# A change to a kernel

A Trainium2 kernel in raw Bass. Each change is traced through the code before it is run; then its result is given, and at the end why.

## The inputs

From the reference program:

~~~python
D_MODEL = 1024
BATCH = 1
SEQ = 512
DEPTH = 2
D_FF = 2816
EPS = 1e-6
FOURIER_GROUPS = 8
FOURIER_GROUP_DIM = 128
FOURIER_WIDTH = FOURIER_GROUPS * FOURIER_GROUP_DIM
DIL_PAIRS = ((128, 1), (512, 4), (2048, 16))
DIL_HEADS_PER_GROUP = 2
DIL_HEAD_DIM = 64
DIL_HEADS = DIL_HEADS_PER_GROUP * len(DIL_PAIRS)
DIL_WIDTH = DIL_HEADS * DIL_HEAD_DIM
DIL_OUT_WIDTH = DIL_HEADS_PER_GROUP * DIL_HEAD_DIM
DIFF_HEADS = 4
DIFF_HEAD_DIM = 64
DIFF_QK_WIDTH = DIFF_HEADS * 2 * DIFF_HEAD_DIM
DIFF_V_DIM = 2 * DIFF_HEAD_DIM
DIFF_V_WIDTH = DIFF_HEADS * DIFF_V_DIM
SUBLN_EPS = 1e-5
Q_BLOCK = 128
IN_WIDTH = FOURIER_WIDTH + 3 * DIL_WIDTH + 2 * DIFF_QK_WIDTH + DIFF_V_WIDTH
N_BRANCHES = 3
NUM_BUCKETS = 32
MAX_DISTANCE = 1024
N_BIAS_HEADS = DIL_HEADS + DIFF_HEADS
NEG_INF = -1e30
DEPTH_2 = 1
MEM_LEN = 256
ATTN_HEADS = 8
ATTN_KV_HEADS = 2
ATTN_HEAD_DIM = 64
ATTN_GROUP = ATTN_HEADS // ATTN_KV_HEADS
WINDOW = 128
ATTN_BLOCK = 128
ROPE_THETA = 10000.0
DN_HEADS = 4
def setup_inputs(seed=0):
    out = dict(first_inputs(seed))
    for name, value in second_inputs(seed + 1).items():
        if name != "x":
            out[name + "_2"] = value
    return out
def setup_inputs(seed=0):
    import zlib
    import numpy as np
    out = dict(_drawn_inputs(seed))
    spreads = {}
    factors = {'b_gate': 7.071,
     'g_dn_out_2': 4.432,
     'attn_sink_2': 8.0,
     'g_mix_post_2': 3.453,
     'g_cross_pre_2': 4.494,
     'g_mem_2': 2.917,
     'g_cross_post_2': 13.168,
     'g_ffn_pre_2': 11.047,
     'g_ffn_post_2': 22.847}
    for name, (base, spread) in spreads.items():
        noise = np.random.default_rng([zlib.crc32(name.encode()), seed]).standard_normal(out[name].shape)
        drawn = base * np.exp(spread * noise) if base else spread * noise
        out[name] = __import__('jax').numpy.asarray(drawn.astype(out[name].dtype))
    for name, factor in factors.items():
        out[name] = (out[name] * factor).astype(out[name].dtype)
    return out
~~~

## The kernel

This version passes the check below. Parts that the changes do not touch are left out, as marked.

~~~python
from contextlib import ExitStack, contextmanager
import numpy as np
import concourse.bass as bass
from concourse import mybir
F32 = mybir.dt.float32
F32R = mybir.dt.float32r
I32 = mybir.dt.int32
ALU = mybir.AluOpType
ACT = mybir.ActivationFunctionType
AX = mybir.AxisListType
ds = bass.ds
P = 128
S = 512
D = 1024
KT = D // P
# ... lines 16 to 18 left out
def tile(t, k, n=S):
    if isinstance(k, int):
        return t[:, k, 0:n]
    return t[:, ds(k, 1), 0:n].rearrange("p o n -> p (o n)")
class Count:
# ... lines 24 to 28 left out
    def now(self, key):
        value = self.n.get(key, self.first.get(key, 0))
        for reg, per in self.loops:
            if per.get(key, 0):
                value = reg * per[key] + value
        return value
    def up(self, key, by=1):
        self.n[key] = self.n.get(key, self.first.get(key, 0)) + by
        return by
    def next(self, key, by=1):
        self.up(key, by)
        return self.now(key)
    def take(self, key):
        value = self.now(key)
        self.up(key)
        return value
    @contextmanager
    def loop(self, eng, n, per):
        start = dict(self.n)
        if self.loops and self.carrier:
            eng.sem_inc(self.carrier, 1)
        with eng.Fori(0, n) as i:
            self.loops.append((i, per))
            yield i
            self.loops.pop()
        got = {k: v - start.get(k, self.first.get(k, 0)) for k, v in self.n.items()}
        got = {k: v for k, v in got.items() if v}
        assert got == {k: v for k, v in per.items() if v}, ("a loop's counts are", got, per)
        for k, v in got.items():
            self.n[k] += (n - 1) * v
LAYER_COLS = {"g_mix": 0, "g_ffn2": 8, "g_next": 16, "b_gate": 24, "subln": 48, "neg_lam": 49, "one_less": 50, "lam_init": 51, "g_square": 52}
LC = 60
TAIL = {n: 2 * LC + 8 * i for i, n in enumerate(
# ... lines 62 to 149 left out
def weight_jobs(w):
    k, m = w.shape
    out = np.zeros((m // P, P, KT * P), np.float32)
    out[:, :, :k] = w.reshape(k // P, P, m // P, P).transpose(2, 1, 0, 3).reshape(m // P, P, k)
    return out
# ... lines 155 to 162 left out
def build(nc, jobs, x_in, small_in, mem_in, pos_in, rel_in, lam_in, dft_in, hot_in, eye_in,
          window_in, chunk_in, swap_in, rows8_in, out):
    NJ = jobs.shape[0]
    with ExitStack() as ctx:
        def sb(name, shape, dt=F32):
            return ctx.enter_context(nc.sbuf_tensor(name, shape, dt))
        def sem(name):
            return ctx.enter_context(nc.semaphore(name))
        raw = sb("raw", [P, 2, KT * P])
        w_hi = sb("w_hi", [P, 2, KT * P], F32R)
        w_lo = sb("w_lo", [P, 2, KT * P], F32R)
        x = sb("x", [P, KT, S])
        u_hi = sb("u_hi", [P, KT, S], F32R)
        u_lo = sb("u_lo", [P, KT, S], F32R)
        m_hi = sb("m_hi", [P, KT, S], F32R)
        m_lo = sb("m_lo", [P, KT, S], F32R)
        T = sb("T", [P, 8, S])
        gr, sg, ur, hf, xsq, acc, std = (T[:, i] for i in range(7))
        rs = sb("rs", [P, S])
        ones = sb("ones", [P, P])
        pt = sb("pt", [P, 30, S])
        tab = sb("tab", [P, BIAS_COLS])
        eye = sb("eye", [P, P])
        stats = sb("stats", [P, 416])
        rs_mem = sb("rs_mem", [P, 256])
# ... lines 188 to 193 left out
        eps = sb("eps", [P, 3])
        ps = [ctx.enter_context(nc.psum_tensor(f"ps{i}", [P, S], F32)) for i in range(8)]
        x_in_part = [sem(f"x_in_part{i}") for i in range(4)]
        raw_full = [sem(f"raw_full{i}") for i in range(2)]
        hi_done = [sem(f"hi_done{i}") for i in range(2)]
        job_half = [sem(f"job_half{i}") for i in range(2)]
        lo_done = [sem(f"lo_done{i}") for i in range(2)]
        job_done = [sem(f"job_done{i}") for i in range(2)]
        evac = [sem(f"evac{i}") for i in range(2)]
        names = """loaded setup_in mixer_in mem_loaded tile_squared par_ready vec_ready vec_stored tab_full
            silu_done h_done m_hi_done m_ready square_done acc_step u_hi_done u_ready stat_done std_done
            dve_step act_step out_done z_full z_act folded middle_full middle_copied pq_full q_copied y_done vt_full vt_done sc_full sc_free
            max_done exp_done prob_done tr_full tr_copied pv_full pv_copied ut_full ut_copied
            rows_full rows_copied mixw_exp mixw_done shares_stored shares_in oT_done total_done
# ... lines 208 to 214 stand in the diff
         max_done, exp_done, prob_done, tr_full, tr_copied, pv_full, pv_copied, ut_full, ut_copied,
         rows_full, rows_copied, mixw_exp, mixw_done, shares_stored, shares_in, oT_done, total_done,
# ... lines 217 to 226 stand in the diff
        AJOB = {**JOB, "raw0": 16, "raw1": 16, "slot0": 1, "slot1": 1, "half0": 1, "half1": 1}
        flat = pt[:, :, :].rearrange("p a n -> p (a n)")
        ident = eye[:, 0:P]
        QB, KB, VB, QC, KC, VC = 8, 11, 14, 17, 21, 25
# ... lines 231 to 263 left out
        pos_i = tabt[:, 6].bitcast(I32)
        window = tabt[:, 7, 0:3 * P]
        swap = tabt[:, 8, 0:P]
        ktok = tabt[:, 0:4]
# ... lines 268 to 273 stand in the diff
        eg = stats[:, 160:192].rearrange("p (c r) -> p c r", c=4)
        decay_ends = [[stats[:, 224 + 8 * d + 16 * i:232 + 8 * d + 16 * i] for i in range(2)] for d in range(2)]
        LANE = [[T[:, i] for i in range(7)], [pt[:, i] for i in range(6)] + [pt[:, 23]]]
        chunk_terms = (chunk_terms0, chunk_terms1)
        chunk_mm, chunk_dve, chunk_act = (chunk_mm0, chunk_mm1), (chunk_dve0, chunk_dve1), (chunk_act0, chunk_act1)
        turned, turn_copied = (turned0, turned1), (turn_copied0, turn_copied1)
        rows_in, decay_done = (rows_in0, rows_in1), (decay_done0, decay_done1)
# ... lines 281 to 289 left out
        SOLVE, STATE, OUTPUT = 14, 15, 16
        X_DONE = 3 * KT
        def inverse_sums(u):
            return stats[:, 56 + 2 * (u % 3):58 + 2 * (u % 3)]
# ... lines 294 to 299 stand in the diff
                    yield d, i // STAGES, i % STAGES
        def memory_part(d, s, stage):
            part, at = divmod(stage, 8)
            return (2 * (s - 1) + part, at) if d == 1 and 1 <= s <= 2 and part < 2 else (0, -1)
# ... lines 304 to 311 left out
        def half_of(half):
            return slice(half * KT * P // 2, (half + 1) * KT * P // 2)
        block = ctx.enter_context(nc.Block())
        @block.sync
        def _(sp):
# ... lines 317 to 319 left out
            with sp.Fori(0, NJ // 2) as i:
                for s in range(2):
                    sp.wait_ge(lo_done[s], i * 2 + 2)
                    sp.dma_start(raw[:, s], jobs[ds(i * 2 + s, 1)].rearrange("o p n -> p (o n)")).then_inc(raw_full[s], 16)
            if NJ % 2:
                sp.wait_ge(lo_done[0], NJ // 2 * 2 + 2)
                sp.dma_start(raw[:, 0], jobs[NJ - 1]).then_inc(raw_full[0], 16)
# ... lines 327 to 331 left out
        def _(pool):
            def low(s, half):
                w = half_of(half)
                pool.tensor_tensor(w_lo[:, s, w], raw[:, s, w], w_hi[:, s, w].bitcast(F32), ALU.subtract).then_inc(lo_done[s], 1)
            for s in range(2):
                pool.sem_inc(lo_done[s], 2)
# ... lines 338 to 347 left out
        def _(pe):
# ... lines 349 to 352 left out
            def job(s, hi, lo, ks=range(KT), ready=None, n=S, stat=False):
                pe.wait_ge(evac[s], c.take(f"evac{s}"))
                product(s, s, hi, lo, ks, ready, n, stat).then_inc(job_done[s], c.up(f"job{s}"))
                if stat is True:
                    statistic(n)
            def product(s, bank, hi, lo, ks, ready=None, n=S, stat=False):
                for k in ks:
# ... lines 360 to 366 left out
                    last = pe.matmul(ps[bank][:, 0:n], w_hi[:, s, w], lo[:, k, 0:n], start=False, stop=k == ks[-1])
                    if k in (KT // 2 - 1, 0) and (k > 0 or KT // 2 - 1 not in ks) and k != ks[-1]:
                        last.then_inc(job_half[s], 1)
                    if stat == "tiles":
                        pe.wait_ge(tile_squared, c.next("tile_squared"))
                        mm = pe.matmul(ps[7][:, :], ones[:, :], T[:, k], start=k == 0, stop=k == KT - 1)
                        if k == KT - 1:
                            mm.then_inc(stat_done, c.up("stat"))
                return last
            def half_job(s, half, hi, lo, ready):
                if half == 0:
                    pe.wait_ge(evac[s], c.take(f"evac{s}"))
                pe.wait_ge(lo_done[s], c.next(f"lo{s}"))
                for k in range(half * KT // 2, (half + 1) * KT // 2):
# ... lines 381 to 385 left out
                    last = pe.matmul(ps[s][:, :], w_hi[:, s, w], lo[:, k], start=False, stop=k == KT - 1)
                if half == 0:
                    last.then_inc(job_half[s], 1)
                else:
                    last.then_inc(job_done[s], c.up(f"job{s}"))
            def part_of_job(s, hi, lo, ks, ready):
                if 0 in ks:
                    pe.wait_ge(evac[s], c.take(f"evac{s}"))
                for k in ks:
                    if k in (0, KT // 2):
                        pe.wait_ge(lo_done[s], c.next(f"lo{s}"))
                    pe.wait_ge(ready[0], ready[1] + (k + 1))
                    w = slice(k * P, k * P + P)
                    pe.matmul(ps[s][:, :], w_hi[:, s, w], hi[:, k], start=k == 0, stop=False)
                    pe.matmul(ps[s][:, :], w_lo[:, s, w], hi[:, k], start=False, stop=False)
                    last = pe.matmul(ps[s][:, :], w_hi[:, s, w], lo[:, k], start=False, stop=k == KT - 1)
                    if k == KT // 2 - 1:
# ... lines 403 to 410 stand in the diff
                c.up("u", 8)
                for part, n in enumerate(FF_PARTS):
                    if part == 0:
                        job(0, u_hi, u_lo, ready=ready, stat=stat)
                        job(1, u_hi, u_lo)
                    with c.loop(pe, n - (part == 0), PJOB):
                        job(0, u_hi, u_lo)
# ... lines 418 to 422 left out
            def fourier():
                def along_channels(g):
                    pe.wait_ge(z_act, c.take("z_act") - 1)
# ... lines 426 to 429 left out
                def dilated_row(i):
                    if i >= 2:
                        pe.wait_ge(rows_copied, c.take("rows_copied"))
# ... lines 433 to 574 left out
            def mixers():
# ... lines 576 to 582 left out
                pe.wait_ge(evac[0], c.now("evac0"))
                pe.wait_ge(evac[1], c.now("evac1"))
# ... lines 585 to 589 left out
                with c.loop(pe, 4, PJOB):
                    for s in range(2):
                        pe.wait_ge(evac[s], c.take(f"evac{s}"))
                        ready = (m_ready, c.now("m")) if s == 0 else None
                        product(s, 2 + s, m_hi, m_lo, range(1), ready)
                        product(s, s, m_hi, m_lo, range(1, 5), ready).then_inc(job_done[s], c.up(f"job{s}"))
# ... lines 596 to 603 left out
            def second():
# ... lines 605 to 611 left out
                for i in range(5):
                    job((i + 1) % 2, u_hi, u_lo)
                    pe.wait_ge(rope_done, c.take("rope_done") - 1)
                    pe.matmul(ps[2 + i % 2][:, :], swap, pt[:, TILE_OF[i]], start=True, stop=True).then_inc(rope_full, c.up("rope_full"))
                window_attention()
                for s in range(2):
                    pe.wait_ge(evac[s], c.now(f"evac{s}"))
# ... lines 619 to 625 stand in the diff
                    job(i % 2, u_hi, u_lo, n=256)
                    if 2 <= i < 6:
                        head_out(i - 2)
                job(0, m_hi, m_lo, ready=(m_ready, m0))
                job(1, m_hi, m_lo)
# ... lines 631 to 648 stand in the diff
                    job(0, u_hi, u_lo)
                    job(1, u_hi, u_lo)
                statistic()
                ffn("tiles")
                statistic()
            def window_attention():
                pe.wait_ge(vt_done, c.take("vt_done"))
# ... lines 656 to 658 left out
                pe.wait_ge(vt_done, c.now("vt_done"))
                pe.wait_ge(rope_done, c.now("rope_done"))
                v = four(pt[:, AV])
                def scores(u):
                    j, r = divmod(u, 4)
                    pe.wait_ge(sc_free, c.take("sc_free"))
                    lo, hi = max(r - 1, 0) * P, min(r + 2, 4) * P
# ... lines 666 to 671 left out
                for u in range(16):
# ... lines 673 to 677 left out
                    pe.wait_ge(tr_copied, c.take("tr_copied"))
# ... lines 679 to 684 left out
                    pe.wait_ge(pv_copied, c.take("pv_copied"))
# ... lines 686 to 690 left out
                free = c.now("ut_copied")
# ... lines 692 to 738 left out
            def lane_pe(d, step, stage):
# ... lines 740 to 769 left out
                elif 1 < stage < SOLVE:
                    m, half = divmod(stage, 2)
# ... lines 772 to 811 left out
                elif stage == OUTPUT:
# ... lines 813 to 819 left out
                    if d == 1:
                        for lane in range(2):
                            if step < 3:
# ... lines 823 to 836 stand in the diff
                def scores(h, q2):
                    if q2 == 0:
                        for s in range(2):
                            pe.wait_ge(evac[s], c.now(f"evac{s}"))
                    pe.wait_ge(sc_free, c.take("sc_free"))
                    for q in range(2):
                        qs = slice((2 * q2 + q) * P, (2 * q2 + q) * P + P)
                        for k in range(2):
                            mm = pe.matmul(ps[2][:, q * 256:q * 256 + 256], pt[:, 2 * h + k, qs], pt[:, 8 + 2 * h + k, 0:256],
# ... lines 846 to 851 stand in the diff
                            scores(h, 1)
                        if h < 3:
                            job(q2, m_hi, m_lo)
                        else:
                            part_of_job(q2, u_hi, u_lo, range(6), ready)
                        pe.wait_ge(prob_done, c.next("prob"))
                        pe.wait_ge(tr_copied, c.take("tr_copied"))
# ... lines 859 to 865 left out
                    pe.wait_ge(pv_copied, c.take("pv_copied"))
# ... lines 867 to 886 left out
        def _(act):
# ... lines 888 to 892 left out
            def split(s, half):
                if half == 0:
                    act.wait_ge(raw_full[s], c.next(f"raw{s}", 16))
                    act.wait_ge(job_half[s], c.take(f"half{s}"))
                else:
                    act.wait_ge(job_done[s], c.take(f"slot{s}"))
                act.activation(w_hi[:, s, half_of(half)], raw[:, s, half_of(half)], ACT.Copy).then_inc(hi_done[s], 1)
# ... lines 900 to 902 left out
            def skip(s):
                c.up(f"job{s}")
                c.up(f"evac{s}")
            def prepare(k, gain, ready, n=S, weight=1.0):
                act.wait_ge(*ready)
                act.activation(xsq[:, 0:n], tile(x, k, n), ACT.Square, scale=weight).then_inc(square_done, c.up("square"))
                act.activation(tile(u_hi, k, n), tile(x, k, n), ACT.Copy, scale=gain).then_inc(u_hi_done, c.up("u_hi"))
# ... lines 910 to 918 left out
                act.activation(tile(m_hi, k), hf if src is None else src, ACT.Copy).then_inc(m_hi_done, c.up("m_hi"))
# ... lines 920 to 989 left out
                act.activation(tile(m_hi, g), T[:, 7 if g % 2 == 0 else 3], ACT.Copy).then_inc(m_hi_done, c.up("m_hi"))
# ... lines 991 to 1062 left out
                    act.activation(tile(m_hi, 1 + h), ps[7 - h % 2][:, :], ACT.Copy, scale=subln).then_inc(m_hi_done, c.up("m_hi"))
                    act.sem_inc(ut_copied, c.up("ut_copied"))
# ... lines 1065 to 1113 left out
            def step(ins):
                ins.then_inc(act_step, c.up("act"))
                act.wait_ge(act_step, c.now("act"))
            def column(at, k):
                return small[:, at + k:at + k + 1] if isinstance(k, int) else small[:, ds(k + at, 1)]
# ... lines 1119 to 1124 left out
            def squares(s, k):
                c.up(f"job{s}")
                act.wait_ge(evac[s], c.next(f"evac{s}"))
                act.activation(xsq, tile(pt, k), ACT.Square).then_inc(square_done, c.up("square"))
# ... lines 1129 to 1145 left out
            def second():
# ... lines 1147 to 1168 left out
                squares(1, 1)
                with c.loop(act, 3, {**AJOB, "square": 2}) as i:
                    pump(1)
                    squares(0, i * 2 + 2)
                    pump(0)
                    squares(1, i * 2 + 3)
# ... lines 1175 to 1190 stand in the diff
                skip(0)
                skip(1)
                cross()
                squares(0, 8)
                pump(0)
                squares(1, 9)
                with c.loop(act, 3, {**AJOB, "square": 2}) as i:
# ... lines 1198 to 1205 left out
                deviation()
            def prepare_tile(k, gain):
                act.wait_ge(x_done, c.next("x"))
                act.activation(T[:, k], x[:, k], ACT.Square).then_inc(tile_squared, 1)
# ... lines 1210 to 1217 stand in the diff
                skip(0)
                skip(1)
                def exps(u):
                    act.wait_ge(max_done, c.next("max"))
# ... lines 1222 to 1230 left out
                for u in range(16):
# ... lines 1232 to 1234 left out
                    act.activation(T[:, 5, 0:n], ps[6][:, 0:n], ACT.Copy).then_inc(tr_copied, c.up("tr_copied"))
# ... lines 1236 to 1245 left out
                for f in range(4):
# ... lines 1247 to 1249 left out
                    act.activation(tile(m_hi, f), ps[7 - f % 2][:, :], ACT.Copy).then_inc(m_hi_done, c.up("m_hi"))
                c.up("m", 4)
            def delta_net():
                def to_tokens(i, dst):
                    act.wait_ge(dn_full, c.next("dn_full"))
                    act.activation(dst, ps[2 + i % 2][:, :], ACT.Copy).then_inc(dn_copied, c.up("dn_copied"))
# ... lines 1256 to 1266 left out
                act.activation(stats[:, 0:32], stats[:, 0:32], ACT.Sqrt, bias=eps[:, 0:1]).then_inc(row_exps, c.up("exps"))
# ... lines 1268 to 1278 left out
                for d, s, stage in lane_stages():
# ... lines 1280 to 1286 left out
                    if stage < SOLVE and stage > 1 and stage % 2 == 0:
                        act.wait_ge(turned[d], c.next(f"turned{d}"))
                        act.activation(LANE[d][3], ps[4 + 3 * d][:, :], ACT.Copy).then_inc(turn_copied[d], c.up(f"turn_copied{d}"))
# ... lines 1290 to 1297 left out
                            act.activation(pt[:, DG + stage // 2 - 1], pt[:, DG + stage // 2 - 1], ACT.Silu)
                    elif stage == SOLVE:
                        act.wait_ge(chunk_mm[d], c.next(f"mm{d}", 13))
                        act.activation(LANE[d][2], ps[2 + 3 * d][:, :], ACT.Copy)
# ... lines 1302 to 1308 stand in the diff
                act.activation(stats[:, 0:16], stats[:, 0:16], ACT.Sqrt, bias=eps[:, 0:1], scale=1.0 / P).then_inc(row_exps, c.up("exps"))
                for i in range(7):
                    skip(i % 2)
                    pump(i % 2)
                    if i >= 2 and i < 6:
                        upper(4 + i - 2)
                skip(1)
                c.up("m", 4)
            def input_act(d, s, stage):
                if (d, s) == (1, 0) and stage % 2 == 0 and stage < 2 * KT:
                    act.wait_ge(acc_step, c.now("acc"))
                    act.activation(rs[:, :], x[:, stage // 2], ACT.Square).then_inc(square_done, c.up("square"))
                    c.up("acc")
            def memory_act(d, s, stage):
                part, at = memory_part(d, s, stage)
                if at == 0:
                    act.wait_ge(u_ready, c.now("u"))
                    act.wait_ge(square_done, c.now("square"))
                    act.dma_start(tabt[:, 8], mem_in[:, 2 * part:2 * part + 2].rearrange("p k n -> p (k n)")).then_inc(mem_loaded, 16)
                elif at in (2, 3):
                    act.wait_ge(mem_loaded, 16 * part + 16)
                    k = 2 * part + at - 2
                    act.activation(u_hi[:, k, 0:256], mem_part[:, at - 2], ACT.Copy, scale=column(TAIL["g_mem"], k)).then_inc(u_hi_done, c.up("u_hi"))
                    c.up("u")
                elif at == 4:
                    act.wait_ge(acc_step, c.now("acc"))
                    act.activation(mem_squares, tabt[:, 8], ACT.Square).then_inc(square_done, c.up("square"))
                    c.up("acc", 2)
            def cross():
                def values_out(h):
                    act.wait_ge(pv_full, c.next("pv_full"))
                    for f in range(2):
                        act.activation(tile(u_hi, 2 * h + f), ps[5 + f][:, :], ACT.Copy).then_inc(u_hi_done, c.up("u_hi"))
                for h in range(4):
                    pump(1)
                    for q2 in range(2):
                        act.wait_ge(max_done, c.next("max"))
                        for q in range(2):
                            ins = act.activation(T[:, 0, q * 256:q * 256 + 256], ps[2][:, q * 256:q * 256 + 256], ACT.Exp, scale=0.0625,
                                                 bias=stats[:, 48 + q:49 + q], accum_out=stats[:, 52 + q:53 + q])
# ... lines 1349 to 1357 left out
                        act.activation(T[:, 2:4, q2 * 256:q2 * 256 + 256], ps[4][:, :].rearrange("p (t n) -> p t n", t=2), ACT.Copy).then_inc(tr_copied, c.up("tr_copied"))
# ... lines 1359 to 1389 left out
        def _(dve):
            c = Count(FIRST, inner_loops)
            dve.memset(ones[:, :], 1.0)
            dve.memset(acc, 0.0).then_inc(dve_step, c.up("dve"))
# ... lines 1394 to 1400 stand in the diff
            dve.memset(eps[:, 2:3], EPS * EPS)
            dve.memset(eps[:, 1:2], 1e-5).then_inc(par_ready, 1)
            dve.memset(relb[32:33], 1.0).then_inc(par_ready, 1)
            dve.wait_ge(dve_step, c.now("dve"))
            def step(ins):
                ins.then_inc(dve_step, c.up("dve"))
                dve.wait_ge(dve_step, c.now("dve"))
            def prepare(k, gain, n=S):
                dve.wait_ge(square_done, c.next("square"))
                if c.n.get("acc", 0) or c.loops:
                    dve.wait_ge(acc_step, c.now("acc"))
                dve.tensor_tensor(acc[:, 0:n], acc[:, 0:n], xsq[:, 0:n], ALU.add).then_inc(acc_step, c.up("acc"))
                dve.wait_ge(u_hi_done, c.next("u_hi"))
                dve.scalar_tensor_tensor(out=tile(u_lo, k), in0=tile(x, k), scalar=gain, in1=tile(u_hi, k).bitcast(F32),
                                         op0=ALU.mult, op1=ALU.subtract).then_inc(u_ready, c.up("u"))
            def reciprocal_rms(n=S):
                dve.wait_ge(std_done, c.next("std"))
                step(dve.reciprocal(rs[:, 0:n], std[:, 0:n]))
            def scaled(s, dst):
                dve.wait_ge(job_done[s], c.next(f"job{s}"))
                dve.tensor_tensor(dst, ps[s][:, :], rs[:, :], ALU.mult).then_inc(evac[s], c.up(f"evac{s}"))
            def lower(k, src=None):
                dve.wait_ge(m_hi_done, c.next("m_hi"))
                dve.tensor_tensor(tile(m_lo, k), hf if src is None else src, tile(m_hi, k).bitcast(F32), ALU.subtract).then_inc(m_ready, c.up("m"))
            def ff_tile(k):
                scaled(0, gr)
                scaled(1, ur)
                dve.wait_ge(evac[1], c.now("evac1"))
# ... lines 1429 to 1431 left out
            def residual(s, k, scale):
                dve.wait_ge(job_done[s], c.next(f"job{s}"))
                dve.scalar_tensor_tensor(out=tile(x, k), in0=ps[s][:, :], scalar=scale, in1=tile(x, k),
                                         op0=ALU.mult, op1=ALU.add).then_inc(evac[s], c.up(f"evac{s}"))
                dve.wait_ge(evac[s], c.now(f"evac{s}"))
# ... lines 1437 to 1462 left out
                        dve.tensor_copy(pt[:, VC + g - 1], ps[6][:, :]).then_inc(vt_done, c.up("vt_done"))
# ... lines 1464 to 1491 left out
            def dilated(g):
# ... lines 1493 to 1495 left out
                dve.tensor_copy(pt[:, VB + g], ps[5][:, :]).then_inc(vt_done, c.up("vt_done"))
# ... lines 1497 to 1499 left out
                for h in range(2):
# ... lines 1501 to 1503 left out
                    if g == 0:
                        dve.memset(l[:, 0:64], -1e30)
                        dve.memset(l[:, 960:1024], -1e30)
                        for r in range(4):
                            lo, hi = (64 if r == 0 else 0), (192 if r == 3 else 256)
# ... lines 1509 to 1611 left out
                    dve.tensor_tensor(o, o, stats[:, 92 - 4 * h:96 - 4 * h, None].broadcast_to([P, 4, P]), ALU.mult).then_inc(oT_done, c.up("oT_done"))
# ... lines 1613 to 1661 left out
            def column(at, k):
                return small[:, at + k:at + k + 1] if isinstance(k, int) else small[:, ds(k + at, 1)]
            def lower_tile(k, gain):
                dve.wait_ge(u_hi_done, c.next("u_hi"))
                dve.scalar_tensor_tensor(out=u_lo[:, k], in0=x[:, k], scalar=column(TAIL[gain], k), in1=u_hi[:, k].bitcast(F32),
                                         op0=ALU.mult, op1=ALU.subtract).then_inc(u_ready, c.up("u"))
            def add_squares():
                dve.wait_ge(square_done, c.next("square"))
                dve.wait_ge(acc_step, c.now("acc"))
                dve.tensor_tensor(acc, acc, xsq, ALU.add).then_inc(acc_step, c.up("acc"))
# ... lines 1672 to 1679 left out
            def keep_with_squares(at):
# ... lines 1681 to 1683 left out
                with c.loop(dve, 4, {**JOB, "square": 2, "acc": 2, "x": 0 if at else 2}) as i:
                    for s in range(2):
                        if not at:
                            normed_input(i * 2 + s)
                        dve.wait_ge(job_done[s], c.next(f"job{s}"))
                        dve.tensor_copy(tile(pt, i * 2 + (s + at)), ps[s][:, :]).then_inc(evac[s], c.up(f"evac{s}"))
                        add_squares()
            def second():
# ... lines 1692 to 1696 left out
                for j in range(2, 8):
                    scaled(j % 2, pt[:, TILE_OF[j]])
                    if j < 7:
                        rotate(j - 2)
# ... lines 1701 to 1725 stand in the diff
                cross()
                keep_with_squares(8)
                reciprocal_rms()
                for k in range(KT):
# ... lines 1730 to 1734 left out
                for part, n in enumerate(FF_PARTS):
                    with c.loop(dve, n, {**JOB, "silu": 1, "h": 1, "m_hi": 1, "m": 1}) as i:
                        ff_tile(i)
                    if part == 0:
                        with c.loop(dve, 4, JOB) as i:
                            for s in range(2):
                                dve.wait_ge(job_done[s], c.next(f"job{s}"))
                                dve.tensor_copy(tile(pt, i * 2 + s), ps[s][:, :]).then_inc(evac[s], c.up(f"evac{s}"))
                    if part == 2:
                        step(dve.memset(acc, 0.0))
                    if part:
                        with c.loop(dve, 4, JOB if part == 1 else {**JOB, "square": 2, "acc": 2}) as i:
                            for s in range(2):
                                dve.wait_ge(job_done[s], c.next(f"job{s}"))
                                dst = tile(pt, i * 2 + s)
                                dve.tensor_tensor(dst, dst, ps[s][:, :], ALU.add).then_inc(evac[s], c.up(f"evac{s}"))
# ... lines 1751 to 1780 left out
                dve.tensor_copy(pt[:, AV], ps[6][:, :]).then_inc(vt_done, c.up("vt_done"))
# ... lines 1782 to 1840 left out
            def delta_net():
# ... lines 1842 to 1892 left out
                    dve.wait_ge(chunk_dve[d], c.now(f"cd{d}"))
                output_squares(0)
                output_squares(3)
# ... lines 1896 to 1901 stand in the diff
                for r in range(4):
                    o = four(pt[:, AO + r])
                    dve.tensor_tensor(o, o, stats[:, 16 + 4 * r:20 + 4 * r, None].broadcast_to([P, 4, P]), ALU.mult).then_inc(oT_done, c.up("oT_done"))
                for h in range(4):
                    if h == 0:
                        for j in range(3):
                            memory_out(j)
# ... lines 1909 to 1912 left out
                    dve.sem_inc(ut_copied, 1)
                    memory_out(3 + h)
                    lower(4 + h)
                    dve.wait_ge(m_ready, c.now("m"))
                memory_out(7)
            def input_dve(d, s, stage):
                if (d, s) == (1, 0) and stage % 2 and stage < 2 * KT:
                    dve.wait_ge(square_done, c.next("square"))
                    dve.wait_ge(acc_step, c.now("acc"))
                    ins = dve.tensor_copy(rs_first[:, :], rs[:, :]) if stage == 1 else \
                        dve.tensor_tensor(rs_first[:, :], rs_first[:, :], rs[:, :], ALU.add)
                    ins.then_inc(acc_step, c.up("acc"))
            def memory_dve(d, s, stage):
                part, at = memory_part(d, s, stage)
                if at in (2, 3):
                    k = 2 * part + at - 2
                    dve.wait_ge(u_hi_done, c.next("u_hi"))
                    dve.scalar_tensor_tensor(out=u_lo[:, k, 0:256], in0=mem_part[:, at - 2], scalar=column(TAIL["g_mem"], k),
                                             in1=u_hi[:, k, 0:256].bitcast(F32), op0=ALU.mult, op1=ALU.subtract).then_inc(u_ready, c.up("u"))
                elif at == 5:
                    dve.wait_ge(square_done, c.next("square"))
                    for half in range(2):
                        square = mem_squares[:, half * 256:half * 256 + 256]
                        if part == 0 and half == 0:
                            ins = dve.tensor_copy(rs_mem[:, :], square)
                        else:
                            dve.wait_ge(acc_step, c.now("acc"))
                            ins = dve.tensor_tensor(rs_mem[:, :], rs_mem[:, :], square, ALU.add)
                        ins.then_inc(acc_step, c.up("acc"))
            def memory_out(j):
                dve.wait_ge(job_done[j % 2], c.next(f"job{j % 2}"))
                dve.tensor_tensor(pt[:, 8 + j, 0:256], ps[j % 2][:, 0:256], rs_mem[:, :], ALU.mult).then_inc(evac[j % 2], c.up(f"evac{j % 2}"))
            def lane_dve(d, s, stage):
# ... lines 1946 to 1964 left out
                elif stage < SOLVE:
                    m, half = divmod(stage, 2)
# ... lines 1967 to 2008 left out
            def decays(d, s, g_row):
                g, dk = gcol[:, s if d == 0 else 3 - s, 4 * d:4 * d + 4], four(LANE[d][5])
                ends, last = decay_ends[d][s % 2], P - 1 if d == 0 else 0
# ... lines 2012 to 2068 left out
                        dve.sem_inc(sc_free, c.up("sc_free"))
# ... lines 2070 to 2100 left out
def arrays_of(i):
    jobs = []
    for l in range(LAYERS):
# ... lines 2104 to 2107 left out
        jobs += [a[0], weight_jobs(i["w_br_a"][l])]
        gates = np.stack([a[1], a[2]], 1).reshape(-1, P, D)
        jobs += [gates[:2], weight_jobs(np.concatenate([i["w_br_b"][l], i["w_br_c"][l]])), gates[2:]]
        jobs.append(weight_jobs(i["w_out"][l]))
        jobs += ffn_jobs(i["w_ffn2_gate"][l], i["w_ffn2_up"][l], i["w_ffn2_down"][l])
    w = i["w_in_2"][0]
    heads = w[:, :512].reshape(D, 2, 4, 64).transpose(0, 2, 1, 3).reshape(D, 512)
# ... lines 2115 to 2121 stand in the diff
    for l in range(2):
        cols = {"g_mix": i["g_mix"][l], "g_ffn2": i["g_ffn2"][l], "b_gate": i["b_gate"][l], "subln": i["subln_g"][l],
                "g_next": i["g_ffn1"][l + 1] if l + 1 < 2 else i["g_final"], "g_square": i["g_final"] if l else np.ones(D)}
        for n, v in cols.items():
# ... lines 2126 to 2165 left out
~~~

## The check

Each version is built for the chip and then run in the instruction-level simulator with its race detector on. The run must end, and the outputs must be finite and agree with the reference within bounds. A version can fail by a data race, a semaphore race, a deadlock, NaN or inf, wrong values, a read of memory that it has not written, or a refusal by the build. The simulator fills memory that was never written with NaN and refuses most reads of bytes that still belong to an earlier tile.

## Change 1, to the kernel above

~~~diff
--- before.py
+++ after.py
@@ -208,7 +208,7 @@
             x_done tab2_in rope_full rope_done conv_done conv_silu rows_step kq_ready bc_full chunk_mm0 chunk_mm1
             gain_squared angles_ready tables_ready tab3_in row_terms row_exps chunk_terms0 chunk_terms1
             chunk_dve0 chunk_dve1 chunk_act0 chunk_act1 turned0 turned1 turn_copied0 turn_copied1 rows_stored rows_in0 rows_in1
-            decay_done0 decay_done1 cross_full0 cross_full1 own_full0 own_full1 own_done0 own_done1 next_ready0 next_ready1 next_full0 next_full1 query_state0 query_state1 dn_full dn_copied vm_full vm_done inner_loops"""
+            decay_done0 decay_done1 cross_full0 cross_full1 own_full0 own_full1 own_done0 own_done1 next_ready0 next_ready1 next_full0 next_full1 query_state0 query_state1 dn_full dn_copied vm_done inner_loops"""
         (loaded, setup_in, mixer_in, mem_loaded, tile_squared, par_ready, vec_ready, vec_stored, tab_full,
          silu_done, h_done, m_hi_done, m_ready, square_done, acc_step, u_hi_done, u_ready, stat_done, std_done,
          dve_step, act_step, out_done, z_full, z_act, folded, middle_full, middle_copied, pq_full, q_copied, y_done, vt_full, vt_done, sc_full, sc_free,
@@ -217,10 +217,10 @@
          x_done, tab2_in, rope_full, rope_done, conv_done, conv_silu, rows_step, kq_ready, bc_full, chunk_mm0, chunk_mm1,
          gain_squared, angles_ready, tables_ready, tab3_in, row_terms, row_exps, chunk_terms0, chunk_terms1,
          chunk_dve0, chunk_dve1, chunk_act0, chunk_act1, turned0, turned1, turn_copied0, turn_copied1, rows_stored, rows_in0, rows_in1,
-         decay_done0, decay_done1, cross_full0, cross_full1, own_full0, own_full1, own_done0, own_done1, next_ready0, next_ready1, next_full0, next_full1, query_state0, query_state1, dn_full, dn_copied, vm_full, vm_done, inner_loops) = [sem(n) for n in names.split()]
+         decay_done0, decay_done1, cross_full0, cross_full1, own_full0, own_full1, own_done0, own_done1, next_ready0, next_ready1, next_full0, next_full1, query_state0, query_state1, dn_full, dn_copied, vm_done, inner_loops) = [sem(n) for n in names.split()]
         FIRST = {k + str(i): 1 for k in ("job", "slot", "half", "evac") for i in range(2)}
         FIRST |= {k: 1 for k in ("q_copied", "vt_done", "sc_free", "tr_copied", "pv_copied",
-                                 "ut_copied", "oT_done", "vm_done")}
+                                 "ut_copied", "oT_done")}
         FIRST |= {"lo0": 2, "lo1": 2, "rope_done": 2, "dn_copied": 2, "rows_copied": 2, "z_act": 2, "y_done": 2}
         JOB = {f"{k}{s}": 1 for k in ("job", "evac") for s in range(2)}
         PJOB = {**JOB, "lo0": 2, "lo1": 2}
@@ -268,6 +268,7 @@
         chunk = tabt[:, 4:8].rearrange("p a n -> p (a n)")
         rows8 = pt[0:8, 28:30].rearrange("p a n -> p (a n)")
         neg_sink = stats[:, 400:408]
+        rs_mem_columns = stats[:, 408:410]
         gcol = stats[:, 96:128].rearrange("p (c r) -> p c r", c=4)
         bcol = stats[:, 128:160].rearrange("p (c r) -> p c r", c=4)
         beg = stats[:, 192:224].rearrange("p (c r) -> p c r", c=4)
@@ -294,6 +295,8 @@
         def vm(f, t):
             i, j = f // 2, (f % 2) * 2 + t
             return pt[:, 24 + i, j * P:j * P + P]
+        def value_bank(t, half):
+            return ps[3 + 2 * t + half]
         def lane_stages():
             for i in range(4 * STAGES):
                 for d in range(2):
@@ -403,8 +406,10 @@
                         last.then_inc(job_half[s], 1)
                     if k == KT - 1:
                         last.then_inc(job_done[s], c.up(f"job{s}"))
-            def statistic(n=S, squares=acc, bank=7):
+            def statistic(n=S, squares=acc, bank=7, columns=0):
                 pe.wait_ge(acc_step, c.next("acc", 8))
+                for t in range(columns):
+                    pe.matmul(ps[bank][:, n + t:n + t + 1], squares[:, t * P:t * P + P], ones[:, 0:1], start=True, stop=True)
                 pe.matmul(ps[bank][:, 0:n], ones[:, :], squares[:, 0:n], start=True, stop=True).then_inc(stat_done, c.up("stat"))
             def ffn(stat=True):
                 ready = (u_ready, c.now("u"))
@@ -619,7 +624,7 @@
                 delta_net()
                 m0 = c.now("m")
                 c.up("m", 8)
-                statistic(256, rs_mem)
+                statistic(256, rs_mem, columns=2)
                 statistic(S, rs_first, 4)
                 pe.wait_ge(u_ready, c.next("u", 8))
                 for i in range(8):
@@ -631,18 +636,13 @@
                 with c.loop(pe, 3, PJOB):
                     job(0, m_hi, m_lo)
                     job(1, m_hi, m_lo)
-                job(0, u_hi, u_lo, n=256)
-                job(1, u_hi, u_lo, n=256)
-                statistic()
-                with c.loop(pe, 3, PJOB):
-                    job(0, u_hi, u_lo, n=256)
-                    job(1, u_hi, u_lo, n=256)
+                for k in range(8):
+                    value_job(k)
+                    if k == 1:
+                        statistic()
                 m0 = c.now("m")
                 c.up("m", 8)
-                for s in range(2):
-                    pe.wait_ge(evac[s], c.now(f"evac{s}"))
-                memory_values()
-                job(0, m_hi, m_lo, ready=(m_ready, m0), stat=True)
+                job(0, m_hi, m_lo, ready=(m_ready, m0), stat="tiles")
                 job(1, m_hi, m_lo)
                 cross()
                 with c.loop(pe, 3, PJOB):
@@ -823,14 +823,20 @@
                                 turn_next(lane)
                             if step:
                                 queries_state(lane)
-            def memory_values():
-                for i in range(4):
-                    pe.wait_ge(vm_done, c.take("vm_done"))
-                    for j in range(4):
-                        f, t = 2 * i + j // 2, j % 2
-                        mm = pe.transpose(ps[7][:, j * P:j * P + P], pt[:, 16 + f, t * P:t * P + P], ident)
-                    mm.then_inc(vm_full, c.up("vm_full"))
-                pe.wait_ge(vm_done, c.now("vm_done"))
+            def value_job(k):
+                s = k % 2
+                for half in range(2):
+                    pe.wait_ge(lo_done[s], c.next(f"lo{s}"))
+                    w = half_of(half)
+                    for t in range(2):
+                        tok = slice(t * P, t * P + P)
+                        bank = value_bank(t, half)
+                        pe.matmul(bank[:, :], u_hi[:, k, tok], w_hi[:, s, w], start=k == 0, stop=False)
+                        pe.matmul(bank[:, :], u_hi[:, k, tok], w_lo[:, s, w], start=False, stop=False)
+                        last = pe.matmul(bank[:, :], u_lo[:, k, tok], w_hi[:, s, w], start=False, stop=k == KT - 1)
+                    if half == 0:
+                        last.then_inc(job_half[s], 1)
+                last.then_inc(job_done[s], c.up(f"job{s}"))
             def cross():
                 ready = (u_ready, c.now("u"))
                 c.up("u", 8)
@@ -846,6 +852,7 @@
                                            start=k == 0, stop=k == 1)
                     mm.then_inc(sc_full, c.up("sc_full"))
                 scores(0, 0)
+                pe.wait_ge(vm_done, 1)
                 for h in range(4):
                     for q2 in range(2):
                         if q2:
@@ -1175,16 +1182,17 @@
                 pump(1)
                 deviation()
                 pump(0)
-                skip(0)
-                skip(1)
-                with c.loop(act, 3, {**AJOB, "square": 1, "u_hi": 1, "x": 1}) as i:
+                c.up("job0")
+                c.up("job1")
+                for k in range(3):
                     pump(1)
                     pump(0)
-                    prepare_m(i)
-                    skip(0)
-                    skip(1)
+                    prepare_m(k)
+                    c.up("job0")
+                    c.up("job1")
                 for k in range(3, 8):
                     prepare_m(k)
+                memory_values()
                 pump(1)
                 deviation()
                 pump(0)
@@ -1210,8 +1218,16 @@
                 act.activation(u_hi[:, k], x[:, k], ACT.Copy, scale=column(TAIL[gain], k)).then_inc(u_hi_done, c.up("u_hi"))
             def prepare_m(k):
                 act.wait_ge(x_done, c.next("x"))
-                act.activation(xsq, tile(x, k), ACT.Square).then_inc(square_done, c.up("square"))
-                act.activation(tile(m_hi, k), tile(x, k), ACT.Copy, scale=column(TAIL["g_cross_pre"], k)).then_inc(u_hi_done, c.up("u_hi"))
+                act.activation(T[:, k], x[:, k], ACT.Square).then_inc(tile_squared, 1)
+                act.activation(m_hi[:, k], x[:, k], ACT.Copy, scale=column(TAIL["g_cross_pre"], k)).then_inc(u_hi_done, c.up("u_hi"))
+            def memory_values():
+                act.wait_ge(job_done[1], c.now("job1"))
+                for t in range(2):
+                    for half in range(2):
+                        out = pt[:, 24 + 2 * half:26 + 2 * half, :].rearrange("p i (m t n) -> p i m t n", m=2, t=2)[:, :, :, t]
+                        ins = act.activation(out, value_bank(t, half)[:, :].rearrange("p (i m n) -> p i m n", i=2, m=2), ACT.Copy,
+                                             scale=rs_mem_columns[:, t:t + 1])
+                ins.then_inc(vm_done, 1)
             def window_attention():
                 pump(1)
                 pump(0)
@@ -1302,7 +1318,7 @@
                         act.activation(LANE[d][3], ps[d][:, :], ACT.Copy).then_inc(chunk_act[d], c.up(f"ca{d}"))
                         c.up(f"mm{d}", 2 if s else 1)
                 act.wait_ge(stat_done, c.next("stat"))
-                act.activation(rs[:, 0:256], ps[7][:, 0:256], ACT.Sqrt, bias=eps[:, 0:1], scale=1.0 / D).then_inc(std_done, c.up("std"))
+                act.activation(rs[:, 0:258], ps[7][:, 0:258], ACT.Sqrt, bias=eps[:, 0:1], scale=1.0 / D).then_inc(std_done, c.up("std"))
                 act.wait_ge(stat_done, c.next("stat"))
                 act.activation(rs_first[:, :], ps[4][:, :], ACT.Sqrt, bias=eps[:, 0:1], scale=1.0 / D).then_inc(std_done, c.up("std"))
                 act.wait_ge(row_terms, c.next("terms"))
@@ -1394,7 +1410,7 @@
             for s in range(2):
                 dve.sem_inc(evac[s], 1)
             dve.sem_inc(y_done, 2)
-            for free in (vt_done, sc_free, oT_done, vm_done):
+            for free in (vt_done, sc_free, oT_done):
                 dve.sem_inc(free, 1)
             dve.sem_inc(rope_done, 2)
             dve.memset(eps[:, 0:1], EPS)
@@ -1701,25 +1717,16 @@
                 window_attention()
                 delta_net()
                 keep_with_squares(0)
-                def memory_pair(i):
-                    memory_out(i * 2 + 8)
-                    memory_out(i * 2 + 9)
                 def cross_input(k):
                     normed_tile(k, 0, "g_mix_post")
-                    add_squares()
                     dve.wait_ge(u_hi_done, c.next("u_hi"))
                     dve.scalar_tensor_tensor(out=tile(m_lo, k), in0=tile(x, k), scalar=column(TAIL["g_cross_pre"], k),
                                              in1=tile(m_hi, k).bitcast(F32), op0=ALU.mult, op1=ALU.subtract).then_inc(m_ready, c.up("m"))
-                memory_pair(0)
+                for s in range(2):
+                    c.up(f"job{s}", 4)
                 reciprocal_rms()
-                step(dve.memset(acc, 0.0))
                 for i in range(8):
                     cross_input(i)
-                    if i < 3:
-                        memory_pair(i + 1)
-                    elif i < 7:
-                        dve.wait_ge(vm_full, c.next("vm_full"))
-                        dve.tensor_copy(pt[:, 21 + i], ps[7][:, :]).then_inc(vm_done, c.up("vm_done"))
                 reciprocal_rms()
                 for s in range(2):
                     scaled(s, pt[:, s])
@@ -1896,6 +1903,7 @@
                 dve.sem_inc(row_terms, c.up("terms"))
                 dve.wait_ge(std_done, c.next("std"))
                 step(dve.reciprocal(rs_mem[:, :], rs[:, 0:256]))
+                step(dve.reciprocal(rs_mem_columns, rs[:, 256:258]))
                 c.up("std")
                 dve.wait_ge(row_exps, c.next("exps"))
                 step(dve.reciprocal(stats[:, 16:32], stats[:, 0:16]))
@@ -2115,7 +2123,7 @@
     few = np.zeros((D, P), np.float32)
     few[:, 0:8], few[:, 32:40] = w[:, 2816:2824], w[:, 2824:2832]
     jobs += [weight_jobs(w[:, 512:640]), weight_jobs(heads), weight_jobs(w[:, 640:2816]), weight_jobs(few), np.zeros((1, P, D), np.float32)]
-    jobs += [weight_jobs(i["w_ckv_2"][0][:, :D]), weight_jobs(i["w_out_2"][0]), weight_jobs(i["w_ckv_2"][0][:, D:])]
+    jobs += [weight_jobs(i["w_ckv_2"][0][:, :D]), weight_jobs(i["w_out_2"][0]), np.ascontiguousarray(i["w_ckv_2"][0][:, D:]).reshape(KT, P, D)]
     jobs += [weight_jobs(i["w_cq_2"][0]), weight_jobs(i["w_co_2"][0])]
     jobs += ffn_jobs(i["w_gate_up_2"][0][:, :2816], i["w_gate_up_2"][0][:, 2816:], i["w_down_2"][0])
     small = np.zeros((P, NSMALL), np.float32)
~~~

### Trace

1. Hunks in order.
- Names: `vm_full` goes, and `vm_done` loses its FIRST value.
- `rs_mem_columns = stats[:, 408:410]`.
- `value_bank` is ps[3+2t+half], banks 3 to 6.
- `statistic` gains `columns`, writing ps[7] columns 256 and 257.
- PE `second`: eight `value_job(k)`, then the first w_cq job with `stat="tiles"`.
- PE `memory_values` is replaced by `value_job`; `cross` waits `vm_done` 1.
- ACT `second`: an unrolled loop, `c.up("job")` for `skip`, and `memory_values`.
- `prepare_m` writes T[:, k] and increments `tile_squared`; ACT `memory_values` writes pt[:, 24:28].
- The square root widens to 258 columns.
- DVE: initial `vm_done` increment gone, memory pairs and squares gone, second reciprocal added.
- Host: value weights are laid out by row block.

2. Weight layout. `weight_jobs` gives (8, 128, 1024); the new array reshapes [1024, 1024] to (8, 128, 1024), so NJ holds. Job k has rows 128k to 128k+127 on partitions. `u_hi[:, k, tok]` has the same 128 rows on partitions and 128 tokens as columns. The product with `w_hi[:, s, w]` is [128 tokens, 512 value columns], one full bank. Summing k=0..7 with `start=k == 0` and `stop=k == KT - 1` completes the contraction. All three hi/lo terms are present.

3. Could `start` in one bank erase another sum? The banks for (t, half) are 3, 4, 5, 6, all distinct. Between value jobs only `statistic()` runs, on ps[7]. No other group opens in 3..6 before V7, so accumulation survives.

4. Are banks 3..6 free at V0? There is no `evac` wait. The preceding w_out jobs wait for all eight `m_ready` values, which follow ACT's `m_hi` copies and DVE's `lower`. ACT read ps[4] for `rs_first` in `delta_net`, before the printed `upper` loop. ACT and DVE are strict FIFO by the Trainium skill, so the last `m_ready` stands after those reads. V0 is behind those jobs in PE order.

5. Weight slots. Call the w_out jobs M0..M7 and w_cq C0, C1. Each pump waits for a slot's current job and loads the one two ahead. After the squares loop, `pump(1)` handles M7 and loads V1; `deviation()` needs the statistic issued after V1; `pump(0)` handles V0 and loads V2.
Trip k=0 handles V1 and V2, loading V3 and V4. Trip 1 handles V3 and V4. Trip 2 handles V5 and V6, loading V7 and C0. `memory_values` then waits for V7, already loadable. The later `pump(1)` handles V7 and loads C1. No wait depends on a later instruction of its own queue.
Half 0 increments `job_half` after its last read of columns 0..511, and `job_done` follows half 1, so `split` and Pool do not overwrite live weights.

6. Do counts still agree? PE ups `job` four times per slot. ACT does one plus three; DVE does `c.up(f"job{s}", 4)`. `evac` is neither taken by PE, incremented by DVE, nor counted by ACT for these jobs. `lo` advances two per job. ACT's eight `square` increments and DVE's eight `add_squares` go together, with PE's eight `acc`. `x`, `u_hi`, `m` stay at eight each. `tile_squared` gets eight increments for eight PE waits in C0, leaving the later FFN group offset correctly. The C0 group still ups `stat` once.

7. T[:, k] overlaps `xsq` (4), `acc` (5) and `std` (6). Can `prepare_m` overwrite a live value? It waits `x_done`, which comes after DVE's `reciprocal_rms`; that waits `std_done`, after ACT read the statistic. So PE has finished `acc`, and DVE has finished `std`. The second `deviation` writes `std` only after `stat_done`, attached to the eighth tile matmul, so T[:, 6] has been read. Cross writes T[:, 0] and T[:, 2:4] later still. `normed_tile` is left out, so its scratch is not visible.

8. The removed `memset(acc)`: must the next sum start clean? Formerly `acc` held the cross-input squares on entering `cross()`. It needed clearing before `keep_with_squares(8)` anyway, so the removed clear could not have served that sum. The clearing line itself is among those left out.

9. The first tile of C0 writes ps[7]; its former reader is the first `deviation`. `tile_squared` 1 follows that ACT read, so the write is ordered. PE waits `m_ready` and then the tile, both supplied before `memory_values`, so C0 need not wait on V7's evacuation.

10. Column statistics. `rs_mem[:, t*128:t*128+128]` is stationary, `ones[:, 0:1]` moving, output [128, 1]: sum over channels per token, landing on token partitions. Both operands are F32. Three `start=True` writes share ps[7]; by the Trainium skill's PSUM page a start clears bits and not data, and nothing here accumulates, so columns 256 and 257 keep their sums. `stat_done` is on the last matmul, and matmuls complete in order. The square root fills rs[:, 0:258], and DVE waits `std_done` before the reciprocal of rs[:, 256:258].

11. Does the partial wait in `statistic` make rs_mem early? Input and memory squares together give 16 increments, while this wait names the first eight. The memory ones come at step 1 and 2 of the lanes, and the statistic is after all of `delta_net`, steps 0..3, with DVE feeding its later stages. The column read stands beside the existing read of the same bytes under that chain.

12. stats[:, 408:410] lies inside width 416, beyond `neg_sink` at 400:408. Other printed stats ranges end below; left-out lines cannot be checked. The write is completed by `step`, and later `x_done` waits order ACT's read behind it.

13. `memory_values` mapping. `vm(f, t)` is tile 24+f//2, block (f%2)*2+t. Output half covers tiles 24+2half+i, block 2m+t; with f=4half+2i+m this is identical. The source columns split as i, m, n in that order. Shapes are both [128, 2, 2, 128]; `scale` is [128, 1], the right token factor. ScalarE may read PSUM and write SBUF.

14. Release. ACT waits job_done[1] at V7's count; C1 cannot raise it earlier because C1 needs the later `pump(1)`. The last of four FIFO activations raises `vm_done` to 1, the only increment. PE waits 1 after `scores(0, 0)`, which writes only ps[2], before cross can use ps[4..6] or read `vm`. C0 and C1 use ps[0], ps[1] and ps[7]. This closes both the bank reuse and the value read.

15. Are u_hi and pt[:, 24:28] stable? Cross writes u_hi only after `pv_full`, behind V7 in PE order. pt[:, 24:28] was delta-net space; all those users precede the last `m_ready`. Key tiles pt[:, 8:16] keep their `evac` protection in `scores`.

16. Forecast: a pass. The riskiest new access is the unguarded V0 write into banks 3..6 and their later reuse; the eight `m_ready` waits close the first, and `pe.wait_ge(vm_done, 1)` the second. Residual risk lies in left-out uses of stats[:, 408:410] and in `normed_tile`.

Verdict before the run: it passes the check (chance of passing: 86 in 100).

### Result

The version passed the check.

## Why change 1 passed

A near version failed with a data race:

~~~text
PsumBankConflict: PSUM bank conflict (core 0): Activation READ(ps3) and the earlier PE WRITE(ps3) both use PSUM bank 3, partitions 0-31, and nothing orders them: the earlier instruction is PE instruction #12927 and engine Activation is only synchronized with PE instructions through #12924.
Prior Instruction I-6012 :  PE Matmult out=[dt.float32@ps3_set:[[512, 128], [1, 512]]] in=[dt.float32r@w_hi_set+1024:[[2048, 128], [1, 512]], dt.float32r@u_lo_set+3584:[[4096, 128], [1, 128]]] start_tensor_calc=False stop_tensor_calc=True tile_size=(128, 128) tile_position=(0, 0) 
[cut]
~~~

From that version to this one (the hunks that bear on the fault; 2 others are left out):

~~~diff
--- before.py
+++ after.py
@@ -838,6 +838,4 @@
                         last.then_inc(job_half[s], 1)
                 last.then_inc(job_done[s], c.up(f"job{s}"))
-                if k == KT - 1:
-                    pe.sem_inc(vm_full, 1)
             def cross():
                 ready = (u_ready, c.now("u"))
@@ -1224,5 +1222,5 @@
                 act.activation(m_hi[:, k], x[:, k], ACT.Copy, scale=column(TAIL["g_cross_pre"], k)).then_inc(u_hi_done, c.up("u_hi"))
             def memory_values():
-                act.wait_ge(vm_full, 1)
+                act.wait_ge(job_done[1], c.now("job1"))
                 for t in range(2):
                     for half in range(2):
~~~

The easiest break is ACT reading banks 3 to 6 before the last value job's matmuls have completed. `last.then_inc(job_done[s], c.up(f"job{s}"))` puts the increment on that job's final matmul, and `act.wait_ge(job_done[1], c.now("job1"))` waits for it. ACT counts one plus three jobs on slot 1, so the value is that of k=7. The next slot-1 job cannot raise it early, because its weights come from a later `pump(1)`. Matmuls complete in program order, so the wait covers all four banks.

The near version waited on `vm_full`, raised by a separate `pe.sem_inc(vm_full, 1)` after that matmul. The Trainium skill's PSUM page decides it: semaphore operations are sequencer instructions, which wait only for dispatch of earlier engine work, so such an increment is no completion signal. The message agrees: ACT reads ps3 while synchronized with PE only through #12924, and the write is #12927. Its operands, `u_lo_set+3584` (7 × 512) and `w_hi_set+1024` (slot 1, first half), make it the k=7, t=0, half=0 write. `memory_values` reads that bank first. The `sem_inc` came after it in program order and still did not cover it.

The trace in hindsight. The forecast was right. Step 14 decided it: the wait on `job_done[1]` at the last value job's count, and the release through `vm_done`. Recounted: 4 slot-1 value jobs, 8 + 8 = 16 `acc` increments, 258 columns, and value tiles 24 to 27 all hold. Step 14 did not say why an attached increment matters, which is what the near version shows. Steps 4, 8, 11, 12 and 15 rested partly on left-out lines (earlier readers of the banks, the clearing of `acc`, the lane order, other uses of `stats`, delta-net users of the value tiles). The pass settles those doubts for the simulated run; a chip run was not run.

To carry over. When PSUM evacuation is handed from PE to ACT by a new wait, check that the increment is attached to the last producing matmul and not issued as a separate `sem_inc` after it.
